# A change to a kernel

A Trainium2 kernel in Tile. Each change is traced through the code before it is run; then its result is given, and at the end why.

## The inputs

From the reference program:

~~~python
D_MODEL = 1024
BATCH = 1
SEQ = 2048
DEPTH = 1
GRID_W = 64
CTX_LEN = 256
N_MIXERS = 2
N_A_LAYERS = (DEPTH + N_MIXERS - 1) // N_MIXERS
N_B_LAYERS = DEPTH // N_MIXERS
EPS = 1e-6
HG_EXPAND = 128
HG_HEADS = D_MODEL // HG_EXPAND
HG_DK = HG_EXPAND
HG_DV = D_MODEL // HG_HEADS
HG_F = HG_HEADS * HG_DK
CHUNK = 64
D_RNN = D_MODEL
LRU_BLOCKS = 4
LRU_BW = D_RNN // LRU_BLOCKS
LRU_CONV_W = 4
LRU_C = 8.0
D_FF = 2816
FFN_CONV_W = 3
kernel_name = "hybrid_hgrn2_rglru_convffn_prefix_dit"
_drawn_inputs = setup_inputs
def setup_inputs(seed: int = 0) -> dict:
    key = jax.random.key(seed)
    ks = iter(jax.random.split(key, 32))
    nrm = lambda shape, s: jax.random.normal(next(ks), shape, jnp.float32) * s
    D = D_MODEL
    a0 = jax.random.uniform(next(ks), (N_B_LAYERS, 2, D_RNN), jnp.float32, 0.9, 0.999)
    sig = a0 ** (1.0 / LRU_C)
    lam = jnp.log(sig) - jnp.log1p(-sig)
    return {
        "x": nrm((BATCH, SEQ, D), 1.0),
        "c": nrm((BATCH, D), 1.0),
        "ctx": nrm((BATCH, CTX_LEN, D), 1.0),
        "c_ctx": nrm((D,), 1.0),
        "w_ada": nrm((DEPTH, D, 6 * D), D ** -0.5),
        "b_ada": nrm((DEPTH, 6 * D), 0.02),
        "norm_g": 1.0 + nrm((DEPTH, 2, D), 0.02),
        "hg_w_in": nrm((N_A_LAYERS, D, 5 * D), D ** -0.5),
        "hg_lb_logits": nrm((N_A_LAYERS + 1, 2, HG_F), 0.1),
        "hg_gnorm": 1.0 + nrm((N_A_LAYERS, HG_DV), 0.02),
        "hg_w_out": nrm((N_A_LAYERS, D, D), D ** -0.5),
        "lru_w_in": nrm((N_B_LAYERS, D, 2 * D_RNN), D ** -0.5),
        "lru_conv_w": nrm((N_B_LAYERS, LRU_CONV_W, D_RNN), LRU_CONV_W ** -0.5),
        "lru_conv_b": nrm((N_B_LAYERS, D_RNN), 0.02),
        "lru_wa": nrm((N_B_LAYERS, 2, LRU_BLOCKS, LRU_BW, LRU_BW), LRU_BW ** -0.5),
        "lru_ba": nrm((N_B_LAYERS, 2, D_RNN), 0.02),
        "lru_wx": nrm((N_B_LAYERS, 2, LRU_BLOCKS, LRU_BW, LRU_BW), LRU_BW ** -0.5),
        "lru_bx": nrm((N_B_LAYERS, 2, D_RNN), 0.02),
        "lru_lambda": lam,
        "lru_w_out": nrm((N_B_LAYERS, D_RNN, D), D_RNN ** -0.5),
        "ffn_w_up": nrm((DEPTH, D, 2 * D_FF), D ** -0.5),
        "ffn_conv_w": nrm((DEPTH, FFN_CONV_W, 2 * D_FF), FFN_CONV_W ** -0.5),
        "ffn_conv_b": nrm((DEPTH, 2 * D_FF), 0.02),
        "ffn_w_down": nrm((DEPTH, D_FF, D), D_FF ** -0.5),
        "final_g": 1.0 + nrm((D,), 0.02),
    }
def setup_inputs(seed=0):
    import zlib
    import numpy as np
    out = dict(_drawn_inputs(seed))
    spreads = {}
    factors = {'ctx': 8.0,
     'c_ctx': 6.804,
     'norm_g': 3.368,
     'hg_lb_logits': 8.0,
     'hg_gnorm': 4.748,
     'ffn_conv_b': 5.261,
     'final_g': 2.82}
    for name, (base, spread) in spreads.items():
        noise = np.random.default_rng([zlib.crc32(name.encode()), seed]).standard_normal(out[name].shape)
        drawn = base * np.exp(spread * noise) if base else spread * noise
        out[name] = __import__('jax').numpy.asarray(drawn.astype(out[name].dtype))
    for name, factor in factors.items():
        out[name] = (out[name] * factor).astype(out[name].dtype)
    return out
~~~

## The kernel

This version passes the check below. Parts that the changes do not touch are left out, as marked.

~~~python
import heapq
import numpy as np
from contextlib import ExitStack, contextmanager
import concourse.bass as bass
import concourse.tile as tile
import concourse.bacc as bacc
from concourse import mybir
from concourse.bass_utils import run_bass_kernel_spmd
F32 = mybir.dt.float32
F32R = mybir.dt.float32r
BF16 = mybir.dt.bfloat16
U32 = mybir.dt.uint32
# ... lines 13 to 17 left out
D = 1024
T = 2048
TC = 256
NH = 8
KT = 8
# ... lines 23 to 28 left out
HJ = HT // 2
# ... lines 30 to 35 left out
def body(ctx, tc, a, out):
    nc = tc.nc
    pe, act, dve, pool, sp = nc.tensor, nc.scalar, nc.vector, nc.gpsimd, nc.sync
    cst = ctx.enter_context(tc.tile_pool(name="cst", bufs=1))
    dr = ctx.enter_context(tc.tile_pool(name="dr", bufs=1, space=DRAM))
    m_rows = [dr.tile([1, D], F32, name=f"m_row{i}") for i in range(4)]
    stash = [dr.tile([128, 4, NH, 128], F32, name=f"stash{i}") for i in range(NT)]
    wsc_d = [dr.tile([128, D], F32, name=f"wsc{k}") for k in range(KT)]
# ... lines 44 to 54 left out
    def rms_scale(dst, ss, n, width):
        i = dve.tensor_scalar(dst, ss, 1.0 / width, EPS, OP.mult, OP.add)
        pool.tensor_tensor(dst, dst, mhalf[:, 0:n], OP.pow)
        return i.ins
    def split(h, l, src):
        i = act.activation(h, src, AF.Copy)
        j = dve.tensor_tensor(l, src, h.bitcast(F32), OP.subtract)
# ... lines 62 to 72 left out
    def pool_(stack, name, bufs=1, **kw):
        return stack.enter_context(tc.tile_pool(name=name, bufs=bufs, reuse_waits="tile", **kw))
# ... lines 75 to 80 left out
        squared.append(act.activation(junk, xt, AF.Square, accum_out=ss).ins)
# ... lines 82 to 89 left out
    def normalize(xt, junk, stp, after=()):
        ss = stp.tile([128, 1], F32, name="ss", tag="ss", bufs=2)
        rs = stp.tile([128, 1], F32, name="rs", tag="rs", bufs=2)
        if after:
            with tc.issue_after(after[0]):
                act.activation(junk, xt, AF.Square, accum_out=ss)
            rms_scale(rs, ss, 1, D)
            with tc.issue_after(after[1]):
# ... lines 98 to 115 left out
    rawp = pool_(ctx, "rawp", 2)
    ch = ctx.enter_context(ExitStack())
    hp = pool_(ch, "hp")
    lp = pool_(ch, "lp")
    c1 = ctx.enter_context(ExitStack())
    hq = pool_(c1, "hq")
    def place(i, shape, dt, name):
        return hp.tile(shape, dt, name=name, tag=f"place{i}", bufs=1)
    TOK = [128, UT, 2, 4, 128]
    LEFT = {"B11": "A11", "T2": "S2", "T1": "S1", "T3": "S3", "B21": "A12", "B22": "S4", "T4": "A22"}
    FACTORS = ("B11", "B21", "T2", "T1", "T3", "B22", "T4")
    PLACE = {"B11": 0, "B21": 1, "T2": 2, "B22": 3}
    PLAIN = {(0, 0): "B11", (0, 1): "B21", (1, 0): "B12", (1, 1): "B22"}
    G_PLAIN = NH - 2
    tok = {}
    tok_d = [{n: dr.tile(TOK, F32, name=f"tok{g}{n}") for n in FACTORS + ("B12",)
# ... lines 132 to 134 left out
    cv_d = [dr.tile([128, 2, 2, 128], F32, name=f"cv{i}") for i in range(NH // 2)]
    cxt_d = dr.tile([128, 2, 2, 2, 4, 128], F32, name="cxt")
    w_d = [[dr.tile([128, 2 * D], F32, name=f"w{h}{ty}") for ty in range(3)] for h in range(NH)]
    def place(i, shape, dt, name):
        return hp.tile(shape, dt, name=name, tag=f"place{i}", bufs=1)
# ... lines 140 to 143 left out
    def ticking():
        clock, agenda, asked = [0], [], []
        def at(when, f):
            heapq.heappush(agenda, (when, len(asked), f))
            asked.append(when)
# ... lines 149 to 151 left out
        def tick():
            clock[0] += 1
            run(clock[0])
        return clock, at, run, tick
    class Blocks:
        def __init__(self, ring):
            self.ring, self.w = ring, {}
        def raws(self, raw):
            self.raw = raw
            self.src = {"A11": raw[0][:, 0], "A12": raw[0][:, 1], "A21": raw[1][:, 0],
                        "A22": raw[1][:, 1]}
        def sums(self, eng, s1, s2):
            a11, a21, a22 = [self.src[n] for n in ("A11", "A21", "A22")]
            eng.tensor_tensor(s1, a21, a22, OP.add)
            eng.tensor_tensor(s2, s1, a11, OP.subtract)
            self.src.update(S1=s1, S2=s2)
        def sum3(self, eng=pool):
            s3 = self.src["A21"]
            eng.tensor_tensor(s3, self.src["A11"], s3, OP.subtract)
            self.src["S3"] = s3
        def sum4(self, into, eng=pool):
            s4 = self.src[into]
            eng.tensor_tensor(s4, self.src["A12"], self.src["S2"], OP.subtract)
            self.src["S4"] = s4
        def split(self, n, w=None):
            if n in self.w:
                return
            if n == "S3" and n not in self.src:
                self.sum3()
            if n == "S4" and n not in self.src:
                self.sum4("S2")
            if w is None:
                w = self.ring()
            self.w[n] = w
            return split(w[:, 0], w[:, 1], self.src[n])
# ... lines 187 to 192 left out
    def early():
        ce = ExitStack()
        pt = pool_(ce, "pt")
        px = pool_(ce, "px")
        p6 = pool_(ce, "p6")
# ... lines 198 to 204 stand in the diff
        def ring():
            return pr.tile([128, 2, 4, 128], F32R, name="w", tag="w")
        def left_place(i, shape, dt, name):
            return (p6 if i == 6 else pt).tile(shape, dt, name=name, tag=f"place{i}", bufs=1)
        LEFT_PLACE = {"T1": 4, "T3": 5, "T4": 6}
        def factor_tile(n):
            f = left_place if n in LEFT_PLACE else place
            return f({**PLACE, **LEFT_PLACE}[n], TOK, F32R, "r" + n)
        def half_tile(tag, bufs, name=None):
            return pb.tile([128, UT, 128], F32, name=name or tag, tag=tag, bufs=bufs)
        def flat(x):
            return x.rearrange("p a b -> p (a b)")
# ... lines 217 to 220 left out
        def stage(t):
            if t < 0:
                staged[t], src, r = st_c[:, t + 2], a["ctx"], t + 2
            else:
                staged[t], src, r = st_u[t // UT - 2][:, t % UT], a["x"], t
            sp.dma_start(staged[t], src[r * 128:(r + 1) * 128])
        def turn_tok(tp, ts, ks):
            for i, k in enumerate(ks):
# ... lines 229 to 235 stand in the diff
        tps += [p0s.tile([128, 2, 2, 128], F32, name="tp", tag=f"tp{g}", bufs=1) for g in (2, 3)]
        ada = [place(i, [128, 4, D], F32, "wada") for i in range(4)]
        junk = st_c[:, 2]
# ... lines 239 to 242 left out
        def raw_v(p):
            raw = []
            for i in range(2):
                if p % 2:
                    r = hp.tile([128, D], F32, name="raw", tag=("Sf", "Sb")[i], bufs=1)
                else:
                    r = rawp.tile([128, D], F32, name="raw", tag="raw")
                sp.dma_start(r, a["w_in"][2 * p + i, 3])
                raw.append(r.rearrange("p (i k n) -> p i k n", i=2, k=4))
            vb[p].raws(raw)
        pool.memset(silp, 0.0)
# ... lines 254 to 260 left out
        dve.tensor_copy(silp[:, :, 0:2], silv)
        for k in range(2, KT):
            ada_load(act, k, 0)
            ada_load(act if k >= KT - 2 else sp, k, 1)
            if k == KT - 3:
# ... lines 266 to 274 left out
        for k in range(KT):
            for c in range(4):
                n = 2 * k + c // 2
                pe.matmul(mp[32 * c:32 * c + 32], silp[:, k],
                          ada[n // 4][:, n % 4, c % 2 * 512:(c % 2 + 1) * 512],
# ... lines 280 to 286 stand in the diff
            pe.transpose(mt[:, j], m2[:, j * 128:(j + 1) * 128], ident)
        for g in range(4):
            turn_tok(tps[g], (-2, -1), (2 * g, 2 * g + 1))
# ... lines 290 to 296 left out
        hmc = [half_tile(f"s{1 + g % 2}", 2, "hm").rearrange("p (k s) n -> p k s n", k=2)
# ... lines 298 to 304 left out
        for f, g in ((evict_ctx, 1), (split_ctx, 0), (evict_ctx, 2), (split_ctx, 1),
                     (vb[0].split, "A12"), (evict_ctx, 3), (split_ctx, 2), (split_ctx, 3)):
# ... lines 307 to 310 left out
        ps = pool_(ce, "pse", 2, space=PSUM)
        aside = place(2, [128, 4, 2, 4, 128], F32R, "aside")
        chain = [made]
        def then(f, *args):
            with behind_of(chain[-1]):
                chain.append(f(*args))
# ... lines 317 to 320 left out
        def w_aside(p):
            for i, n in enumerate(("A21", "A22")):
                then(vb[p].split, n, aside[:, 2 * (p == 1) + i])
        def w_main(p):
            for n in ("A11", "A12"):
                if n not in vb[p].w:
                    then(vb[p].split, n, aside[:, 2 + (n == "A12")] if p == 3 else None)
        def z_tile(tag):
            return ps.tile([128, UT, 128], F32, name=tag, tag=tag)
        hm0 = px.tile([128, KT, UT, 128], F32, name="hm0", tag="X", bufs=1)
        rhs = {}
        def unit0(k):
# ... lines 333 to 339 left out
        def unit1(k):
            tp = z_tile("tr")
            turn_tok(tp.rearrange("p (i j) n -> p i j n", i=1), range(HT + UT, NT), (k,))
            hm1[k] = hm = half_tile(f"s{1 + k // 4}", 2, "hm")
# ... lines 344 to 349 left out
            sp.dma_start(tok_d[1]["B12"][:, :, :, k], b.bitcast(F32))
            return made
        def differences(j):
            if j == 0:
                for n in ("T2", "T1", "T3", "T4"):
                    rhs[n] = factor_tile(n)
            t1, t4 = hm0[:, j], hm0[:, j + 4]
            a12, a22 = hm1[j], hm1[j + 4]
            def put(n, src):
                split(rhs[n][:, :, 0, j], rhs[n][:, :, 1, j], src)
# ... lines 360 to 362 left out
            put("T2", a22)
            put("T1", t1)
            pool.tensor_tensor(t4, t4, a22, OP.subtract)
            put("T3", a12)
            put("T4", t4)
        def context_row(p, i, z):
            for kh, n in enumerate(("A21", "A22") if i else ("A11", "A12")):
                w = vb[p].w[n]
                for k in range(4):
                    h, l = [cxt[:, kh, :, x, k] for x in range(2)]
                    first, last = kh == k == 0, kh == 1 and k == 3
                    pe.matmul(z, w[:, 0, k], h, start=first, stop=False, skip_group_check=True)
# ... lines 375 to 388 stand in the diff
        w_main(1)
        w_aside(1)
# ... lines 391 to 397 stand in the diff
            if p == 2:
                raw_v(3)
            if p >= 2:
                w_main(p)
                w_aside(p)
# ... lines 403 to 411 stand in the diff
                h, l = r[:, :, 0, k], r[:, :, 1, k]
                pe.matmul(z, w[:, 0, k], h, start=start and k == 0, stop=False,
                          skip_group_check=True)
# ... lines 415 to 417 left out
        def finished(g, p, i, u, o, z=None):
            h, t0 = p.h + i, HT * g + UT * u
            if p.ty == 4:
                act.activation(o, o if z is None else z, AF.Silu)
                for j in range(UT):
                    sp.dma_start(stash[t0 + j][:, 3, h], o[:, j])
            else:
                if z is not None:
                    act.activation(o, z, AF.Copy)
                turned_out(o, v_d[h][t0 // UT])
        def product(g, p, n):
            w, r, s = p.w.pop(LEFT[n]), rhs[n], p.z
            if n in ("B11", "T2"):
                z = s["a" if n == "B11" else "b"] = z_tile("za")
            elif n in ("T1", "T3"):
                z = s["d" if n == "T1" else "c"] = z_tile("zd" if n == "T1" else "zc")
            else:
# ... lines 435 to 463 stand in the diff
            return raw_ring[0][:, (raw_ring[1] - 1) % 4]
        class Heads(Blocks):
# ... lines 466 to 475 stand in the diff
                        sp.dma_start(r.rearrange("p i k n -> p (i k n)"), a["w_in"][self.h + i, self.ty])
                    self.sums(pool, *[pb.tile([128, 4, 128], F32, name=n, tag=n) for n in ("s1", "s2")])
                self.split(LEFT[n])
        todo = []
# ... lines 480 to 497 stand in the diff
        def unit1_norms():
            for t in range(HT + UT, NT):
                normalize(staged[t], st_c[:, 3], pb)
        def unit1_step(i):
            k = (0, 4, 1, 5, 2, 6, 3, 7)[i]
            then(unit1, k)
            if i % 2:
                differences(k - 4)
        at(c0 + 1, unit1_norms)
        for i in range(KT):
            at(c0 + 4 + 3 * i, lambda i=i: unit1_step(i))
        def keep_plain():
# ... lines 510 to 516 stand in the diff
                side.append(hq.tile([128, 4, D], F32, name="side", tag="cxt", bufs=1))
            xs, hs = [[side[0][:, 2 * i + u] for u in range(2)] for i in range(2)]
            hms = [h.rearrange("p (k n) -> p k n", k=KT) for h in hs]
            (a11, a21), (a12, a22) = [[h[:, 0:4], h[:, 4:8]] for h in hms]
            def load():
                for u in range(2):
                    t = UT * u + j
                    sp.dma_start(xs[u], a["x"][t * 128:(t + 1) * 128])
                    normalize(xs[u], hs[u], pb)
            def turn(u, g):
                transpose_mod(xs[u], hms[u], g, ps, A1[0], B1[0], "tr", 2, True)
            def put(n, src):
                p, tag = ((hp, "Sf"), (hp, "Sb"), (lp, "stg"))[len(put_) % 3]
                put_.append(n)
                b = p.tile([128, 2, 4, 128], F32R, name="stg", tag=tag, bufs=1)
                split(b[:, 0], b[:, 1], src)
                sp.dma_start(tok_d[0][n][:, j], b.bitcast(F32))
            def sums12():
                dve.tensor_tensor(a11, a12, a11, OP.subtract)
                dve.tensor_tensor(a12, a22, a12, OP.subtract)
            def sums34():
                dve.tensor_tensor(a22, a22, a11, OP.subtract)
                dve.tensor_tensor(a21, a21, a22, OP.subtract)
            at(now, load)
            for i, (u, g) in enumerate(((0, 0), (0, 1), (1, 0), (1, 1))):
                at(now + 8 + i, lambda u=u, g=g: turn(u, g))
            for i, f in enumerate((lambda: put("B11", a11), lambda: put("B21", a21),
# ... lines 544 to 553 stand in the diff
                spare.extend([hq.tile([128, 4, D], F32, name="spare", tag="cxt", bufs=1), 0])
            spare[1] += 1
            return spare[0][:, (spare[1] - 1) % 4]
        def ada_rest():
            def load(n):
                i, k = divmod(n, KT)
# ... lines 560 to 564 left out
            for i in range(4):
                acc_ = hp.tile([128, D], F32, name="acc", tag=("Sf", "Sb")[i % 2], bufs=1)
                for k in range(KT):
                    raw = ahead.pop(0)
                    if KT * i + k + 2 < 4 * KT:
                        ahead.append(load(KT * i + k + 2))
# ... lines 571 to 577 left out
                for n in range(2):
                    z = ps.tile([1, 512], F32, name="z", tag="tr")
                    pe.matmul(z, ones, acc_[:, n * 512:(n + 1) * 512], start=True, stop=True)
# ... lines 581 to 587 stand in the diff
                for kk in PLAIN:
                    if PLAIN[kk] != "B12":
                        rhs[PLAIN[kk]] = block(*kk)
            elif i == 0:
# ... lines 592 to 609 stand in the diff
                    sp.dma_start(block(1, 0).bitcast(F32), tok_d[0]["B12"])
        run(1 << 30)
        for _ in rest:
            pass
        ce.close()
# ... lines 615 to 628 left out
    def gate_row(g, i, bias_col, p=rawp):
        sp.dma_start(g, m_rows[i].to_broadcast([128, D]))
        b = p.tile([128, D], F32, name="raw", tag="raw")
# ... lines 632 to 640 left out
    def heads_core(kq, o_, t, oi_tile, small_tile, between=(), urgent=False):
# ... lines 642 to 644 left out
        for hs in q4s:
            oi = oi_tile()
            for j in range(4):
                h = hs.start + j
                pe.matmul(oi[:, j], kq[:, 1, h], Sb[:, h], start=True, stop=True)
            ois.append(oi)
        for hs, oi in zip(q4s, ois):
# ... lines 652 to 656 left out
        def updates(hs=range(NH)):
            for h in hs:
                dve.scalar_tensor_tensor(Sb[:, h], Sb[:, h], decb[:, h, t:t + 1],
# ... lines 660 to 662 left out
        for hs, oi in zip(q4s, ois):
# ... lines 664 to 679 left out
        for hs in q4s:
# ... lines 681 to 687 left out
    clock, at, run, tick = ticking()
    Sf = hp.tile([128, NH, 128], F32, name="Sf", tag="Sf", bufs=1)
    Sb = hp.tile([128, NH, 128], F32, name="Sb", tag="Sb", bufs=1)
    gap_ = pool_(c1, "gap_")
    gap_.tile([128, 64], F32, name="gap", tag="gap", bufs=1)
    wp = pool_(c1, "wp", 4)
    fix = pool_(c1, "fix")
    gp = pool_(c1, "gp", 2)
    xp = pool_(c1, "xp")
    def mixer_scan():
        ps = pool_(c1, "ps", space=PSUM)
# ... lines 699 to 721 left out
        Fs = [fix.tile([128, 2, n, SEG], F32, name=f"F{i}") for i, n in enumerate((NS, NS, 8))]
        ABs = [fix.tile([128, UT, 128], F32, name=f"AB{d}") for d in range(2)]
        TBs = [fix.tile([128, 4, n, 4], F32, name=f"TB{i}") for i, n in enumerate((UT, UT, 2))]
        TXs = [fix.tile([128, 2, n, 4], F32, name=f"TX{i}") for i, n in enumerate((UT, UT, 2))]
# ... lines 726 to 729 left out
        def step(z, w, r, k, ticks=True):
# ... lines 731 to 733 left out
            pe.matmul(z, w[:, 1, k], h, start=False, stop=k == KT - 1, skip_group_check=True)
            if ticks:
                tick()
        def acc(z, w, rs):
            for k in range(KT):
                step(z, w, rs[k // 4], k, z.shape[1] == UT or k % 2)
        def project(w, u):
            n = 2 if u is None else UT
            z = ps.tile([128, n, 128], F32, name="z", tag="pj", bufs=3)
            acc(z, w, [cxt[:, kh] if u is None else tok[u, kh] for kh in range(2)])
            return z
        passed = []
        def gates(d, h, u, z):
            ns = 8 if u is None else NS
            F = Fs[2 if u is None else u][:, d, 0:ns, 1:SEG]
# ... lines 749 to 758 left out
        def factors(h, u, t0, q):
            nt = 2 if u is None else UT
            ns = 4 * nt
            F = Fs[2 if u is None else u]
            S = gp.tile([128, 2, ns, SEG], F32, name="S", tag="S", bufs=1)
            flat = lambda x: x.rearrange("p c t -> p (c t)")
            for d in range(2):
                dve.tensor_tensor_scan(flat(S[:, d]), flat(F[:, d]), flat(d1[:, 0:ns]), 0.0,
# ... lines 767 to 774 left out
            TB, TX = [x[2 if u is None else u] for x in (TBs, TXs)]
# ... lines 776 to 785 left out
            def scaled(dst, src, w):
                w = w[..., None].to_broadcast(list(w.shape) + [32])
                dve.tensor_tensor(dst, src, w, OP.mult)
            if u is None:
# ... lines 790 to 797 left out
            for d in range(2):
                Fr = flat(F[:, d])[:, ::-1]
                dve.tensor_tensor_scan(Fr, Fr, flat(d1)[:, ::-1], 1.0, OP.mult, OP.max)
# ... lines 801 to 835 left out
        def values(src):
            v = gp.tile([128, src.shape[1], 128], F32, name="v", tag=f"v{src.shape[1]}", bufs=2)
            sp.dma_start(v, src)
            return v
        def context_state(h, kd, sd, v):
            kt = turned(kd, 0, 2)
            kv = ps.tile([128, 2, 2, 128], F32, name="kv", tag="kv")
            for s in range(2):
                for d in range(2):
                    pe.matmul(kv[:, d, s], kt[:, s, d], v[:, s], start=True, stop=True)
            kb = gp.tile([128, 2, 128], F32, name="kb", tag="sk", bufs=2)
            act.activation(kb, kv[:, 0], AF.Copy)
            dve.tensor_copy(Sf[:, h], kv[:, 1, 0])
            dve.scalar_tensor_tensor(Sf[:, h], Sf[:, h], sd[:, 1, 1:2], kv[:, 1, 1],
                                     OP.mult, OP.add)
            dve.scalar_tensor_tensor(Sb[:, h], kb[:, 1], sd[:, 0, 0:1], kb[:, 0],
                                     OP.mult, OP.add)
        def f_state(h, t0):
            if t0 >= HT and h >= NH - 2:
                return tops[0][:, 4 * (NH - 1) + h - NH + 2]
            return Sf[:, h]
        def unit_steps(h, t0, made, v):
            kd, sd, ke, qp, qi, qm, km = made
            kts, states = [], []
            at_ = gp.tile([128, UT, 128], F32, name="at", tag="at", bufs=2)
# ... lines 861 to 904 left out
            def outputs(p):
                st = [f_state(h, t0)] + [states[0][:, i] for i in range(UT - 1)]
                o = ps.tile([128, 2, 128], F32, name="o", tag="o")
                for i in range(2):
# ... lines 909 to 911 left out
                    if late:
                        pe.matmul(o[:, i], qi[:, 0, 4 * s:4 * s + 4], Sb[:, h], start=False, stop=False)
# ... lines 914 to 943 left out
        def gate1(now):
# ... lines 945 to 949 left out
            at(now + 8, lambda: tied(lambda: dve.tensor_tensor(g1, g1, b, OP.add)))
        def out_scaled(k, now):
            raw = spare_raw()
            sp.dma_start(raw, a["w_out"][k * 128:(k + 1) * 128, :])
            at(now + 8, lambda: tied(lambda: dve.scalar_tensor_tensor(
                raw, raw, vec[:, V_GN:V_GN + 1], g1s[0], OP.mult, OP.mult)))
            at(now + 14, lambda: sp.dma_start(wsc_d[k], raw))
        wraw, tops, last_kv, last_o, gls = {}, [], [], [], []
        def load_out_weight(k):
            if k < 4:
                p, tag = ((xp, "hm"), (xp, "xt"), (rawp, "raw"), (rawp, "raw"))[k]
                wraw[k] = p.tile([128, D], F32, name="wraw", tag=tag, bufs=1 if p is xp else 2)
            elif k % 2 == 0:
# ... lines 963 to 967 left out
        def load_top(hs, parts=range(4)):
            if not tops:
                tops.append(hq.tile([128, 4 * NH, 128], F32, name="top", tag="cxt", bufs=1))
                pool.tensor_copy(tops[0][:, 4 * (NH - 1):4 * (NH - 1) + 2], Sf[:, NH - 2:NH])
                gls.extend(p.tile([128, KT, 128], F32R, name="gh", tag=m, bufs=1)
                           for p, m in ((hp, "Sf"), (lp, "stg")))
            hs = slice(hs[0], hs[-1] + 1)
            for i in parts:
                sp.dma_start(top_part(i)[:, hs], stash[NT - 1][:, i, hs])
# ... lines 977 to 979 left out
        def top_outputs(hs):
# ... lines 981 to 985 left out
            for j, h in enumerate(hs):
                pe.matmul(oi[:, j], qb[:, h], Sb[:, h], start=True, stop=True)
            r = slice(hs[0], hs[-1] + 1)
            dve.tensor_tensor(o[:, r], o[:, r], oi, OP.add)
            for j, h in enumerate(hs):
                act.activation(oi[:, j], o[:, h], AF.Square, accum_out=ss[:, j:j + 1])
            rms_scale(rs[:, 0:n], ss[:, 0:n], n, 128)
            for h in hs:
                dve.scalar_tensor_tensor(Sb[:, h], Sb[:, h], decb[:, h, t:t + 1], kv[:, h],
                                         OP.mult, OP.add)
        def top_scaled(hs):
            for j, h in enumerate(hs):
# ... lines 998 to 1000 left out
        def top_turned(hs):
            r = slice(hs[0], hs[-1] + 1)
            tp = ps.tile([128, len(hs), 128], F32, name="tp", tag="tr")
            for j, h in enumerate(hs):
# ... lines 1005 to 1009 left out
        def last_out(o):
# ... lines 1011 to 1016 left out
            dve.scalar_tensor_tensor(Sb[:, h], Sb[:, h], decb[:, h, t:t + 1], last_kv[0][:, 1],
                                     OP.mult, OP.add)
            def turn():
# ... lines 1020 to 1022 left out
            at(clock[0] + 5, turn)
# ... lines 1024 to 1029 left out
        def weight(g, h, ty):
            if (g, h, ty) not in wts:
                wts[g, h, ty] = w = wp.tile([128, 2, KT, 128], F32R, name="w", tag="w")
                flat = w.bitcast(F32).rearrange("p i k n -> p (i k n)")
                if g and ty < 3:
                    sp.dma_start(flat, w_d[h][ty])
                else:
                    raw = rawp.tile([128, D], F32, name="raw", tag="raw")
                    sp.dma_start(raw, a["w_in"][h, ty])
                    split(w[:, 0], w[:, 1], raw.rearrange("p (k n) -> p k n", k=KT))
                    if ty < 3:
                        sp.dma_start(w_d[h][ty], flat)
            return wts[g, h, ty]
# ... lines 1043 to 1045 left out
        def head(g, h):
            t0 = [HT * g, HT * g + UT]
            last = g == 1 and h == NH - 1
            def ctx_gates():
                for d in range(2):
# ... lines 1051 to 1057 stand in the diff
            def query(u, after):
                q = swish(project(weight(g, h, 0), u), "q")
                v = values(v_d[h][t0[u] // UT])
                for f, dt in zip(unit_steps(h, t0[u], factors(h, u, t0[u], q), v), after):
                    at(clock[0] + dt, f)
            def out_gate(hh, u):
                keep_gate(hh, t0[u], swish(project(weight(g, hh, 4), u), "q"))
# ... lines 1065 to 1076 stand in the diff
                for hh in (NH - 2, NH - 1):
                    weight(g, hh, 4)
                c = clock[0]
                for k in range(4):
                    at(c + 2 + k, lambda k=k: load_out_weight(k))
                for n, k in enumerate((4, 5, 6, 7)):
                    at(c + 8 + n, lambda k=k: load_out_weight(k))
# ... lines 1084 to 1086 left out
                for k in range(4):
                    at(clock[0] + 1 + 2 * k, lambda k=k: split_out_weight(k))
                out_gate(NH - 1, 1)
        for g in range(2):
            for h in range(NH):
                c = clock[0]
                if g == 1 and h == 0:
                    tok.clear()
                    for kk, n in PLAIN.items():
                        sp.dma_start(block(*kk).bitcast(F32), tok_d[1][n])
                if g == 1 and h == 2:
                    at(c + 2, lambda now=c + 2: gate1(now))
                if g == 1 and 2 <= h < 6:
# ... lines 1100 to 1113 stand in the diff
                    at(c + 72, lambda: top_turned(hs))
                head(g, h)
        run(1 << 30)
        for k in range(4, KT):
# ... lines 1118 to 1129 left out
    RIGHT = ("B11", "T2", "T1", "T3", "B21", "B22", "T4")
    EARLY = ("B11", "B21", "B22")
# ... lines 1132 to 1137 left out
    h2p = pool_(h2s, "h2p", side="right")
# ... lines 1139 to 1155 left out
    def split_w(p, src, tag, bufs):
        w = p.tile([128, 2, 4, 128], F32R, name="w", tag=tag, bufs=bufs)
        split(w[:, 0], w[:, 1], src)
        return w
    fq = ctx.enter_context(ExitStack())
    qp = pool_(fq, "qp", side="right")
    PLACE_Q = {"T1": "ghl", "T2": "kq"}
    ghl2 = qp.tile([128, 2, 2, KT, 128], F32R, name="ghl", tag="ghl", bufs=1)
# ... lines 1164 to 1184 left out
    RING = NFF // 2
    rung = []
    def ring_tile(shape):
        rung.append(0)
        if (len(rung) - 1) % RING < 2:
            return rawp.tile(shape, F32R, name="w", tag="raw", bufs=2)
# ... lines 1191 to 1199 left out
    def mixer_out(c3):
        wn = pool_(c3, "wn", 2)
        wk = pool_(c3, "wk", 2)
        ps = pool_(c3, "ps2", 2, space=PSUM)
# ... lines 1204 to 1221 left out
        def residual(n, lat, gh, gl, between={}):
            cs = slice(n * 512, (n + 1) * 512)
            y = ps.tile([128, 512], F32, name="y", tag="y")
            for k in range(KT):
                pe.matmul(y, gh[:, k], w_out_part("h", k)[:, cs], start=k == 0, stop=False)
                pe.matmul(y, gh[:, k], w_out_part("l", k)[:, cs], start=False, stop=False)
                pe.matmul(y, gl[:, k], w_out_part("h", k)[:, cs], start=False, stop=k == KT - 1)
# ... lines 1229 to 1243 left out
        def put(n, t, src):
            half, j = t // HT, t % HT // 2
            if half == 1 and n in EARLY:
                split(rhs[n][:, j, 0], rhs[n][:, j, 1], src)
# ... lines 1248 to 1250 left out
            elif (t, n) in ((2, "T2"), (2, "T4")):
                w = ghl2[:, 1, 0 if n == "T2" else 1].rearrange("p (a k) n -> p a k n", a=2)
            elif (t, n) in ((2, "T1"), (1, "B22")):
                w = lp.tile([128, 2, 4, 128], F32R, name="w", tag="stg", bufs=1)
            else:
                w = rawp.tile([128, 2, 4, 128], F32R, name="w", tag="raw", bufs=2)
            put_split.append(split(w[:, 0], w[:, 1], src))
# ... lines 1258 to 1260 left out
        def norm2_hm(xn, on_act):
            hm = wn.tile([128, KT, 128], F32, name="hm", tag="hm", bufs=3)
# ... lines 1263 to 1265 left out
        def modulated2(t, hm):
            a, b = hm[:, 0:4], hm[:, 4:8]
            if t % 2:
                t3 = wn.tile([128, 4, 128], F32, name="t3", tag="t3", bufs=1)
                dve.tensor_tensor(t3, b, a, OP.subtract)
                put("B22", t, b)
                put("T3", t, t3)
# ... lines 1273 to 1278 left out
            put("B11", t, a)
            put("B21", t, b)
            put("T1", t, a1)
            put("T2", t, b1)
            dve.tensor_tensor(b, b, b1, OP.subtract)
            put("T4", t, b)
# ... lines 1285 to 1288 left out
        gs = [first_out[0]]
# ... lines 1290 to 1294 left out
        def turn():
            gs.append(heads_T(t - 1))
# ... lines 1297 to 1301 left out
        for t in range(NT - 1, -1, -1):
            lat = next_lat
            steps = ()
            if prev is not None:
# ... lines 1306 to 1318 left out
            g = gs.pop(0)
# ... lines 1320 to 1322 left out
            else:
                residual(0, lat, *g, between={KT - 1 if t == NT - 2 else 1: turn} if t else {})
            if t == 1:
                load_rhs(1, "T2")
                for p in first:
                    p.load()
            if t == 0:
                for q, p in enumerate(first):
                    p.split("A11", hp.tile([128, 2, 4, 128], F32R, name="w", tag=("Sf", "Sb")[q],
                                           bufs=1))
            residual(1, lat, *g, between={5: turn} if t == NT - 1 else
# ... lines 1334 to 1349 left out
        last_put.append(hp.tile([128, 2, 4, 128], F32R, name="w", tag="Sb", bufs=1))
# ... lines 1351 to 1355 left out
        for q, p in enumerate(first):
            z = ps.tile([128, HJ, 128], F32, name="z", tag="y")
            multiplied = acc_mm(z, p.w.pop("A11"), rhs["B11"], True)
            u2 = h2p.tile([128, HJ, 128], F32, name="u2", tag="u2", bufs=2)
# ... lines 1360 to 1371 left out
        for q, p in enumerate(first):
            z, u2 = al[q]
# ... lines 1374 to 1385 left out
        for q, p in enumerate(first):
            u2, _ = begun[q]
# ... lines 1388 to 1400 left out
    LOOK = RING - 2
# ... lines 1402 to 1445 left out
    def mid_steps(ms):
        m0, m1 = ms
        both = lambda m, i: [lambda: (m.tap(i, 1), m.tap(i, 0)), lambda: m.tap(i, 2)]
        return (both(m0, 1) + both(m1, 1) + both(m0, 0) + both(m1, 0)
                + [m0.out, m1.out])
    todo = []
# ... lines 1452 to 1495 left out
    loaded = set()
# ... lines 1497 to 1499 left out
    for q, (u2, ug) in enumerate(begun):
# ... lines 1501 to 1511 left out
    loaded.update(id(p) for p in first)
# ... lines 1513 to 1517 left out
    ready, added = 4, []
# ... lines 1519 to 1531 left out
            u2s[q] = h2p.tile([128, HJ, 128], F32, name="u2", tag="u2", bufs=2)
# ... lines 1533 to 1630 left out
        raw = []
        for i, blk in enumerate(blocks):
            if i == len(blocks) - 1:
                r = h2p.tile([128, 512], F32, name="u2", tag="u2", bufs=2)
# ... lines 1635 to 1795 left out
def layout(x, c, ctx, c_ctx, w_ada, b_ada, norm_g, hg_w_in, hg_lb_logits, hg_gnorm, hg_w_out,
# ... lines 1797 to 1802 left out
    w_in = f(hg_w_in)[0].reshape(KT, 128, 5, NH, 128).transpose(3, 2, 1, 0, 4).reshape(NH, 5, 128, D)
# ... lines 1804 to 1819 left out
~~~

## The check

Each version is built for the chip and then run in the instruction-level simulator with its race detector on. The run must end, and the outputs must be finite and agree with the reference within bounds. A version can fail by a data race, a semaphore race, a deadlock, NaN or inf, wrong values, a read of memory that it has not written, or a refusal by the build. The simulator fills memory that was never written with NaN and refuses most reads of bytes that still belong to an earlier tile. Tile gives a tile its slot at its first write; tiles of one tag take their slots in the order in which the code first writes them, while other ready work may be reordered; a deadlock over slots is found when the kernel is built.

## Change 1, to the kernel above

~~~diff
--- before.py
+++ after.py
@@ -198,7 +198,7 @@
         pb = pool_(ce, "pb", 2)
         pg = pool_(ce, "pg")
         pg.tile([128, 32], F32, name="gap", tag="gap", bufs=1)
-        pr = pool_(ce, "pr", 7)
+        pr = pool_(ce, "pr", 6)
         p0 = ExitStack()
         p0s = pool_(p0, "p0s", space=PSUM)
         clock, at, run, tick = ticking()
@@ -229,7 +229,7 @@
                 for j, t in enumerate(ts):
                     pe.transpose(tp[:, i, j], staged[t][:, k * 128:(k + 1) * 128], ident)
         silv = sil.rearrange("p (two k) -> p k two", two=2)
-        silp = flat(half_tile("out", 5, "silp"))[:, 0:KT * 32].rearrange("p (k n) -> p k n", k=KT)
+        silp = flat(half_tile("out", 4, "silp"))[:, 0:KT * 32].rearrange("p (k n) -> p k n", k=KT)
         tps = [p0s.tile([128, 2, 2, 128], F32, name="tp", tag=f"tp{g}", bufs=1) for g in range(2)]
         mp = p0s.tile([128, 512], F32, name="mps")
         mt = p0s.tile([128, 4, 128], F32, name="mt")
@@ -280,7 +280,7 @@
                           start=k == 0, stop=k == KT - 1, skip_group_check=True)
         with tc.issue_after(squared[-1]):
             made = vb[0].split("A11")
-        m2 = flat(half_tile("out", 5, "m2"))
+        m2 = flat(half_tile("out", 4, "m2"))
         with behind_of(made):
             act.activation(m2, mp, AF.Copy)
         for j in range(4):
@@ -375,14 +375,14 @@
                     pe.matmul(z, w[:, 0, k], l, start=False, stop=False, skip_group_check=True)
                     pe.matmul(z, w[:, 1, k], h, start=False, stop=last, skip_group_check=True)
                     tick()
-        def turned_out(o, dst):
+        def turned_out(o, dst, after=6):
             def turn():
                 tr = z_tile("tr")
                 for i in range(UT):
                     pe.transpose(tr[:, i], o[:, i], ident)
                 act.activation(o, tr, AF.Copy)
                 sp.dma_start(dst, o)
-            at(clock[0] + 6, turn)
+            at(clock[0] + after, turn)
         w_aside(0)
         with behind_of(chain[-1]):
             norms(range(HT, HT + 2))
@@ -391,7 +391,7 @@
         with behind_of(chain[-1]):
             norms(range(HT + 2, HT + 4))
         for k in range(KT):
-            at(clock[0] + 34 + 5 * k, lambda k=k: then(unit0, k))
+            at(clock[0] + 36 + 5 * k, lambda k=k: then(unit0, k))
         for p in range(4):
             if p == 1:
                 raw_v(2)
@@ -403,9 +403,9 @@
             z = z_tile("zc").rearrange("p (i s) n -> p i s n", i=2)
             for i in range(2):
                 context_row(p, i, z[:, i])
-            o = half_tile("out", 5)
+            o = half_tile("out", 4)
             act.activation(o, z.rearrange("p i s n -> p (i s) n"), AF.Copy)
-            turned_out(o, cv_d[p].rearrange("p i s n -> p (i s) n"))
+            turned_out(o, cv_d[p].rearrange("p i s n -> p (i s) n"), 14)
         c0 = clock[0]
         def multiply(z, w, r, start):
             for k in range(4):
@@ -435,29 +435,24 @@
                 z = s[{"B21": "a", "B22": "d", "T4": "c"}[n]]
             multiply(z, w, r, n[0] == "T" and n != "T4" or n == "B11")
             if n == "B11":
-                s["u2"] = half_tile("u2", 4)
+                s["u2"] = half_tile("u2", 7)
                 act.activation(s["u2"], z, AF.Copy)
             elif n == "T2":
                 dve.tensor_tensor(s["u2"], s["u2"], z, OP.add)
             elif n == "T1":
-                s["o"] = half_tile("out", 5)
+                s["o"] = half_tile("out", 4)
                 dve.tensor_tensor(s["o"], s["u2"], z, OP.add)
             elif n == "T3":
                 dve.tensor_tensor(s["o"], s["o"], z, OP.add)
                 finished(g, p, 1, 1, s["o"])
             elif n == "B21":
-                finished(g, p, 0, 0, half_tile("out", 5), z)
+                finished(g, p, 0, 0, half_tile("out", 4), z)
             else:
-                o = half_tile("out", 5)
+                o = half_tile("out", 4)
                 dve.tensor_tensor(o, s["u2"], z, OP.add)
                 finished(g, p, *((0, 1) if n == "B22" else (1, 0)), o)
-        raw_ring, raw_first = [], []
+        raw_ring = []
         def raw_tile():
-            if len(raw_first) < 4:
-                p, tag = ((rawp, "raw"), (rawp, "raw"), (hp, "Sf"), (hp, "Sb"))[len(raw_first)]
-                raw_first.append(p.tile([128, 2, 4, 128], F32, name="raw", tag=tag,
-                                        bufs=2 if p is rawp else 1))
-                return raw_first[-1]
             if not raw_ring:
                 raw_ring.extend([px.tile([128, 4, 2, 4, 128], F32, name="raw", tag="X", bufs=1), 0])
             raw_ring[1] += 1
@@ -466,10 +461,14 @@
             def __init__(self, ty, h):
                 super().__init__(ring)
                 self.ty, self.h, self.z, self.loaded = ty, h, {}, False
+            def first_half(self, tile):
+                sp.dma_start(tile, a["w_in"][self.h, self.ty])
+                self.src = dict(zip(("A11", "A12"), (tile.rearrange("p (i k n) -> p i k n", i=2, k=4)[:, i]
+                                                     for i in range(2))))
             def prepare(self, n):
                 if LEFT[n] in self.w:
                     return
-                if not self.loaded:
+                if not self.loaded and not (n in ("B11", "B21") and hasattr(self, "src")):
                     self.loaded = True
                     self.raws([raw_tile() for _ in range(2)])
                     for i, r in enumerate(self.raw):
@@ -480,18 +479,25 @@
         vs = [Heads(3, 2 * i) for i in range(4)]
         for p, b in zip(vs, vb):
             p.w.update({n: b.w[n] for n in ("A11", "A12")})
+        gs = [Heads(4, h) for h in range(0, G_PLAIN, 2)]
+        for i, p in enumerate(gs):
+            p.first_half(rawp.tile([128, D], F32, name="raw", tag="raw") if i < 2 else
+                         hp.tile([128, D], F32, name="raw", tag="Sf", bufs=1))
         for i in (0, 2):
             todo += [(1, p, n) for n in ("B11", "B21") for p in vs[i:i + 2]]
+        todo += [(1, p, n) for n in ("B11", "B21") for p in gs[0:2]]
+        todo.append((1, gs[2], "B11"))
         for i in (0, 2):
             todo += [(1, p, n) for n in FACTORS[2:] for p in vs[i:i + 2]]
-        gs = [Heads(4, h) for h in range(0, G_PLAIN, 2)]
-        todo += [(1, p, n) for n in FACTORS for p in gs[0:2]]
-        todo += [(1, gs[2], n) for n in ("B11", "T2", "B21", "T1", "T3", "B22", "T4")]
+            if i == 0:
+                todo.insert(-9, (1, gs[2], "B21"))
+                todo += [(1, gs[2], n) for n in ("T2", "T1", "T3", "B22", "T4")]
+        todo += [(1, p, n) for n in FACTORS[2:] for p in gs[0:2]]
         turn_over = len(todo)
         for ty in (3, 4):
             for i in (0, 4):
-                ps_ = [Heads(ty, h) for h in (i, i + 2)]
-                todo += [(0, p, n) for n in FACTORS for p in ps_]
+                both = [Heads(ty, h) for h in (i, i + 2)]
+                todo += [(0, p, n) for n in FACTORS for p in both]
         last_use = {}
         for i, (g, p, n) in enumerate(todo):
             last_use[g, n] = i
@@ -510,7 +516,7 @@
             for kk, n in PLAIN.items():
                 if n != "B12":
                     sp.dma_start(tok_d[1][n], tok[kk].bitcast(F32))
-        at(c0 + 34, keep_plain)
+        at(c0 + 60, keep_plain)
         side = []
         def side_tokens(j, now):
             if not side:
@@ -544,10 +550,10 @@
                                    lambda: put("B12", a12), lambda: put("B22", a22), sums12,
                                    lambda: put("T1", a11), lambda: put("T3", a12), sums34,
                                    lambda: put("T2", a22), lambda: put("T4", a21))):
-                at(now + 13 + 2 * i, f)
+                at(now + 12 + 2 * i, f)
         put_ = []
         for j in range(UT):
-            side_tokens(j, c0 + 36 + 32 * j)
+            side_tokens(j, c0 + 38 + 30 * j)
         spare = []
         def spare_raw():
             if not spare:
@@ -581,7 +587,10 @@
                     act.activation(row[:, n * 512:(n + 1) * 512], z, AF.Copy)
                 sp.dma_start(m_rows[i], row)
         rest = ada_rest()
-        LOOK = 5
+        def load_factor(n):
+            rhs[n] = factor_tile(n)
+            sp.dma_start(rhs[n].bitcast(F32), tok_d[0][n])
+        LOOK = 4
         ready = 0
         for i, (g, p, n) in enumerate(todo):
             if i == 4:
@@ -592,18 +601,17 @@
                 rhs["B11"], rhs["B21"] = block(0, 0), block(0, 1)
             if i == turn_over:
                 for m in range(34):
-                    at(clock[0] + 2 + 6 * m, lambda: next(rest, None))
+                    at(clock[0] + 30 + 5 * m, lambda: next(rest, None))
             while ready < min(i + 1 + LOOK, len(todo)):
                 g_, p_, n_ = todo[ready]
-                if i < 8 and ready >= 8:
-                    break
                 p_.prepare(n_)
                 ready += 1
             product(g, p, n)
             if last_use[g, n] == i:
-                if g == 1:
-                    rhs[n] = factor_tile(n)
-                    sp.dma_start(rhs[n].bitcast(F32), tok_d[0][n])
+                if g == 1 and n in ("B11", "B21"):
+                    at(c0 + 162, lambda n=n: load_factor(n))
+                elif g == 1:
+                    load_factor(n)
                 elif n == "T2":
                     tok.clear()
                     tok.update({kk: rhs[m] for kk, m in PLAIN.items() if m in rhs})
@@ -1051,7 +1059,7 @@
                     gates(d, h, None, project(weight(g, h, 2 - d), None))
                 cv = values(cv_d[h // 2][:, h % 2])
                 context = factors(h, None, None, None)
-                at(clock[0] + 17, lambda: context_state(h, *context, cv))
+                at(clock[0] + 20, lambda: context_state(h, *context, cv))
             def gate(u):
                 for d in range(2):
                     gates(d, h, u, project(weight(g, h, 2 - d), u))
@@ -1065,12 +1073,12 @@
             if g == 0:
                 ctx_gates()
             gate(0)
-            query(0, (18, 20, 24, 28))
+            query(0, (18, 20, 27, 31))
             gate(1)
             n = order.index((g, h)) + 1
             if n < len(order):
                 weight(*order[n], 2)
-            query(1, (14, 19, 21, 23) if last else (18, 20, 24, 28))
+            query(1, (14, 19, 21, 23) if last else (18, 20, 27, 31))
             if n < len(order):
                 weight(*order[n], 1)
             if last:
@@ -1100,14 +1108,14 @@
                     for i in range(2):
                         at(c + 14 + 24 * i, lambda k=2 * (h - 2) + i, t=c + 14 + 24 * i: out_scaled(k, t))
                 if g == 1 and h == NH - 2:
-                    at(c + 34, lambda: load_top(range(6)))
+                    at(c + 36, lambda: load_top(range(6)))
                     for i, hs in enumerate(((0, 1, 2, 3), (4, 5))):
                         at(c + 45 + 12 * i, lambda hs=hs: top_outputs(hs))
                         at(c + 58 + 14 * i, lambda hs=hs: top_scaled(hs))
                         at(c + 70 + 11 * i, lambda hs=hs: top_turned(hs))
                 if g == 1 and h == NH - 1:
                     hs = (NH - 2,)
-                    at(c + 36, lambda: load_top(hs, range(3)))
+                    at(c + 38, lambda: load_top(hs, range(3)))
                     at(c + 46, lambda: top_outputs(hs))
                     at(c + 58, lambda: top_scaled(hs))
                     at(c + 60, lambda: load_top(hs, (3,)))
~~~

### Trace

1. The hunks in order.
 - Pool `pr` goes from 7 to 6 buffers. Tag `out` goes from 5 to 4 at all its sites, `silp` and `m2` included.
 - `turned_out` gains `after=6`, and the context calls pass 14.
 - `unit0` starts at 36+5k instead of 34+5k.
 - Tag `u2` goes from 4 to 7. `raw_first` is removed, so every `raw_tile` comes from px tag `X`.
 - `first_half` loads A11/A12 of three gate heads into `raw`, `raw` and `Sf`. `prepare` skips the full load for them.
 - `todo` is reordered, with `insert(-9, ...)`.
 - `keep_plain` moves to c0+60. Side tokens move to 38+30j, with puts at 12+2i.
 - `load_factor` for B11/B21 is delayed to c0+162. `LOOK` becomes 4, the `i < 8` guard goes, and `rest` runs at 30+5m.
 - In the mixer, `context_state` is at +20 and the steps at 27 and 31. `load_top` is at 36 and 38.

2. Space. One ring tile is 2·4·128·4 = 4096 bytes. With UT = 4 a half tile is 2048 bytes. The changes are −4096 −2048 +3·2048 = 0 bytes in `early`. The removed raw tiles and the new ones use existing tags of the same size, 4096 bytes. No growth.

3. Order of `todo`.
 - Indices 0–7 are B11,B11,B21,B21 for vs0/1 and then for vs2/3. 8–11 are the same for gs0/1. 12 is gs2 B11.
 - Ten vs0/1 entries bring the length to 23, and `insert(-9, ...)` lands at index 14. So 13 is vs0 T2, 14 is gs2 B21, 15 is vs1 T2, and 16–23 are T1,T3,B22,T4 in pairs.
 - 24–28 are gs2, 29–38 are vs2/3, 39–48 are gs0/1, and `turn_over` = 49.
 - Each of the three gate heads still has all seven factors once.

4. PSUM `za`, two buffers. Index 12 takes one slot for gs2 "a". Index 13 takes the other for vs0 "b", which the DVE add into `u2` reads. Index 14 finishes gs2 "a", and only then does index 15 take a slot. The insertion keeps at most two live. `zd` and `zc` are opened by T1/T3 and closed by B22/T4 within one pair or one head, so two each suffice.

5. `u2`: seven B11 products (vs0–3, gs0–2) come before the first T4 at index 22. That is seven live tiles for seven slots. The eighth is at index 49, long after T4 of vs0.

6. Does the ring of six deadlock?
 - vb0, vb1 and vb2 hold A11/A12 in it, six tiles. vb3 uses `aside[:, 2 + (n == "A12")]`.
 - At i=4 index 8 is prepared and needs a seventh tile. Product 0 has already read vb0 A11.
 - i=5, 6 and 7 find products 2, 1 and 3 emitted. i=8 finds product 4, and i=9 finds product 6.
 - In steady state indices i to i+4 are prepared, five tiles. It closes.

7. Does `raw_tile` take tag `X` while `hm0` is still to be read? The line with `tick()` in `multiply` is left out. Four ticks a product, as in `context_row`, agree with the constants. `prepare` returns early for vs B11/B21, and for the gate heads `hasattr(self, "src")` skips the load. The first `raw_tile` is for index 13 at i=9, clock c0+36. `differences(3)` runs at c0+4+21 = c0+25. The order holds.

8. Raw slots rotate by four. vs0 takes 0,1 and vs1 takes 2,3. gs2 T2 (index 24, prepared at i=20) takes 0,1 after vs0 A22 was split for index 22 at i=18. vs2 takes 2,3 at i=25, after index 23 was prepared. vs3 takes 0,1 at i=26, in which index 30 follows index 28. The `s1`/`s2` sums, two buffers, follow the same rotation. The g=0 `Heads` have no `src`, so `prepare` loads them in full.

9. The first halves. gs0/1 reuse `raw` after `w_main(2)` and `w_aside(2)` have split it. gs2 uses `Sf` after the splits of vb3. Its A12 is split for index 14 at i=10, c0+40. The first side `put` into `Sf` comes at c0+38+12 = c0+50. Closed by ten ticks.

10. `out` with four slots. The four context tiles are allocated at c0−48, −32, −16 and 0, and turned at c0−34, −18, −2 and +14. Indices 2, 3, 6 and 7 allocate at c0+12, 16, 28 and 32, each after the turn it needs. T4 of vs0 (c0+92) needs T1 of vs0, turned at c0+76+6 = 82. gs2 T1 at c0+104 needs B22 of vs0, turned at 90. No new tile precedes its predecessor's last read.

11. `aside` shares place 2 with factor T2, whose first write is coded at c0+7, while product 7 still reads `aside`. Can the added splits close a cycle? T2 waits for product 7. That product needs `za` evictions into `out` tiles from step 10, whose transposes up to c0+14 come before the blocked `unit1(6)` at c0+19. The new splits coded before product 7 wait only for products 0–3. Other ready work may pass the blocked write, so no cycle appears.

12. Does `unit0` arrive in time? The four context passes give 64 ticks, so k=7 runs at 71, that is c0+7. The first B21 starts at c0+8. k=3 is at 51, before c0. One tick of margin, in the right order.

13. The side tokens. Step j ends with T4 at now+30, the same clock as the next `load`, which overwrites the tile through `hs`. The heap key is `(when, len(asked), f)`, and T4 of step j was asked first, so it is emitted first. The last turn is at +11 and the first put at +12.

14. The factors. The last side writes are B11 at c0+140, B21 at 142, T2 at 156 and T4 at 158. `load_factor` for B11/B21 is at 162, after `keep_plain` at 60 has read places 0 and 1, after the last g=1 use at index 14, and before index 49 at c0+196. T2's last g=1 use ends at c0+164, after 156. `rest` ends at 30+165 = 195, within the 224 ticks of g=0, and is drained anyway.

15. The mixer. Context at +20 comes before query 0 at +24, so its factor tiles are read before the next set is made. For a query at Q, the next factors are at Q+24 and the next head's context factors at Q+32. The last step, at Q+31, precedes that. From query 1, context factors are at +8 and the next query's at +32, again after 31. Two buffers serve this. The tags made inside `factors` are partly left out.

16. `load_top` at c+36 follows the last step of head 5 at c+31, where the gap was 6 and is now 5. For head 6 it is 38 against 31. The stash write in `outputs` is left out. `Sf` is copied into `tops` before `gls` takes its tag. The printed lines show no read before its write.

17. Weighing. No fault is found. The riskiest new access is the normalize write over the side tile at the same clock as the T4 put, closed by the `len(asked)` tie-break. Next are the six-slot ring, closed by product 0 preceding the split at i=4, and the delayed B11/B21 load. What stays open is the left-out mixer tags and the stash timing. The forecast is a pass.

Verdict before the run: it passes the check (chance of passing: 77 in 100).

### Result

The version passed the check. It also gave the right result on a Trainium2 chip.

## Why change 1 passed

A near version produced NaN or inf:

~~~text
NonfiniteError: tok0B11_131 has 393216 nan elements, 75%
~~~

From that version to this one:

~~~diff
--- before.py
+++ after.py
@@ -551,5 +551,5 @@
                                    lambda: put("T1", a11), lambda: put("T3", a12), sums34,
                                    lambda: put("T2", a22), lambda: put("T4", a21))):
-                at(now + 13 + 2 * i, f)
+                at(now + 12 + 2 * i, f)
         put_ = []
         for j in range(UT):
@@ -588,4 +588,7 @@
                 sp.dma_start(m_rows[i], row)
         rest = ada_rest()
+        def load_factor(n):
+            rhs[n] = factor_tile(n)
+            sp.dma_start(rhs[n].bitcast(F32), tok_d[0][n])
         LOOK = 4
         ready = 0
@@ -606,7 +609,8 @@
             product(g, p, n)
             if last_use[g, n] == i:
-                if g == 1:
-                    rhs[n] = factor_tile(n)
-                    sp.dma_start(rhs[n].bitcast(F32), tok_d[0][n])
+                if g == 1 and n in ("B11", "B21"):
+                    at(c0 + 162, lambda n=n: load_factor(n))
+                elif g == 1:
+                    load_factor(n)
                 elif n == "T2":
                     tok.clear()
~~~

The delicate place is the DRAM reload of B11 and B21. The new `todo` moves their last g=1 uses to indices 12 and 14, which end at c0+52 and c0+60. The side tokens write `tok_d[0][n][:, j]` one slice at a time: with `c0 + 38 + 30 * j` and `now + 12 + 2 * i`, the last B11 slice is issued at c0+140 and the last B21 slice at c0+142. `at(c0 + 162, lambda n=n: load_factor(n))` issues the read after all four slices, and well before index 49 needs it at c0+196. This follows from the code: Tile orders a read only behind writes already issued.

The near version loaded B11 right after product 12, at c0+52. Its puts ran at +13, so only slice 0 (c0+51) had been issued; slice 1 came at c0+81. `TOK` has 524288 elements, and three of four slices are 393216, exactly the message's 75% NaN on `tok0B11_131`.

The other differing line moves the whole series of puts and sums one tick earlier, and with it the T4 put from now+31 to now+30. At +31 it would follow the next `load`, whose normalize overwrites the tile; at +30 it ties, and `len(asked)` puts it first. The message shows nothing of that second fault, so its effect is not run.

The old order kept B11 in use until index 42 (c0+172), after its last put at c0+145.

The trace in hindsight. Step 14 decided it: puts at c0+140 and c0+142, load at 162, use at c0+196, all of which recount correctly. Step 13 gives the right reason for the T4 tie. Step 17 ranked the delayed load below the T4 tie and the ring; the near run shows that the load was a place that really broke. Step 7 rested on the left-out tick line of `multiply`, inferred as four a product; the 75% agrees with that clock. Step 15 left tags inside `factors` open and step 16 the stash write in `outputs`; the passing run and the correct chip result show no failure from either.

To carry over. When a reordered work list makes a tile's last use earlier and a DRAM reload hangs on that last use, compare the reload's clock with the clock of the last slice written to that DRAM tensor, slice by slice.
